# A change to a kernel

A Trainium2 kernel in raw Bass. Each change is traced through the code before it is run; then its result is given, and at the end why.

## The inputs

From the reference program:

~~~python
D_MODEL = 1024
BATCH = 1
SEQ = 1024
DEPTH = 1
DEC_BATCH = 8
DEC_SEQ = 4
PAST_LEN = 1024
PAGE_SIZE = 128
SWA_HEADS = 8
SWA_KV_HEADS = 2
SWA_HEAD_DIM = 64
SWA_GROUP = SWA_HEADS // SWA_KV_HEADS
SWA_WIDTH = SWA_HEADS * SWA_HEAD_DIM
KV_WIDTH = SWA_KV_HEADS * SWA_HEAD_DIM
WINDOW = 128
SWA_SCALE = SWA_HEAD_DIM ** -0.5
CHUNK = 128
CHUNK_GROUPS = 4
CHUNK_GROUP_DIM = 128
CHUNK_WIDTH = CHUNK_GROUPS * CHUNK_GROUP_DIM
MEM_LEN = 256
MEM_HEADS = 4
MEM_HEAD_DIM = 128
MEM_WIDTH = MEM_HEADS * MEM_HEAD_DIM
MEM_SCALE = MEM_HEAD_DIM ** -0.5
N_BRANCH = 3
BRANCH_WIDTH = 512
IN_WIDTH = SWA_WIDTH + 2 * KV_WIDTH + 2 * CHUNK_WIDTH + MEM_WIDTH + N_BRANCH * D_MODEL
PEER_HEADS = 8
PEER_N_KEYS = 128
PEER_N_EXPERTS = PEER_N_KEYS * PEER_N_KEYS
PEER_QUERY_DIM = 256
PEER_HALF = PEER_QUERY_DIM // 2
PEER_TOPK = 16
PEER_BLOCK = 128
EPS = 1e-6
NEG = -1e30
kernel_name = 'gated_chunkmlp_swa_mem_peer_step'
~~~

The reference program's inputs, by name, type and shape:

~~~text
x_prompt: float32 [1, 1024, 1024]
x_sample: float32 [8, 4, 1024]
cache_swa_k: float32 [1, 8, 128, 2, 64]
cache_swa_v: float32 [1, 8, 128, 2, 64]
cache_mem_k: float32 [1, 8, 256, 4, 128]
cache_mem_v: float32 [1, 8, 256, 4, 128]
mem_prompt: float32 [1, 256, 1024]
norm1_g: float32 [1, 1024]
w_in: float32 [1, 1024, 5376]
b_gate: float32 [1, 3, 1024]
swa_sinks: float32 [1, 8]
chunk_norm_g: float32 [1, 512]
chunk_ws: float32 [1, 4, 128, 128]
chunk_bs: float32 [1, 4, 128]
mem_norm_g: float32 [1, 1024]
w_mem_kv: float32 [1, 1024, 1024]
w_branch_out: float32 [1, 3, 512, 1024]
w_out: float32 [1, 1024, 1024]
norm2_g: float32 [1, 1024]
peer_wq: float32 [1, 1024, 2048]
peer_subkeys: float32 [1, 2, 128, 128]
peer_u: float32 [1, 16384, 1024]
peer_v: float32 [1, 16384, 1024]
final_norm_g: float32 [1024]
~~~

## The kernel

This version passes the check below. Parts that the changes do not touch are left out, as marked.

~~~python
from contextlib import ExitStack
import numpy as np
import concourse.bass as bass
from concourse import mybir
F32, U32, BF16 = mybir.dt.float32, mybir.dt.uint32, mybir.dt.bfloat16
ALU = mybir.AluOpType
ACT = mybir.ActivationFunctionType
AX = mybir.AxisListType
P = 128
D = 1024
DC = D // P
PROMPT = 1024
# ... lines 13 to 32 left out
NBR = 3
BC = 4
EPS = 1e-6
NEG = -1e30
PH = 8
K = 16
NK = 128
EXPERTS = NK * NK
PAIRS = PH // 2
SLOTS = PH * K
LOWEST = -3.0e38
STAIRS = ((0, 2, K), (2, 8, 5), (8, K, 1))
STAIR = [sum((min(a, last) - first) * columns for first, last, columns in STAIRS if a > first) for a in range(K + 1)]
CANDS = STAIR[K]
assert all(b < next(c for first, last, c in STAIRS if first <= a < last) for a in range(K) for b in range(K // (a + 1)))
assert CANDS <= NK
FQ, FM, FU = 0, GQ, GQ + MH
FEATS = FU + CG
WK = FU
BLOCKS = FEATS + 1
NB = 4
BATCHES = SLOTS // NB
GROUPS = P // SAMPLE
SMP_BATCHES = BATCHES // GROUPS
TOTAL = BATCHES * PTILES + SMP_BATCHES
UR, VR = 8, 8
GROUP_TILES = ((0,), (1, 2), (3, 4, 5), (6, 7, 8))
NG = len(GROUP_TILES)
WIDEST = 3 * P
WSLOT = DC * 512
FBANKS, NBANKS = 6, 2
def group_of(t):
    return next(g for g, tiles in enumerate(GROUP_TILES) if t in tiles)
def width(t):
    return SAMPLE if t == PTILES else P
def local(t):
    return P * (t - GROUP_TILES[group_of(t)][0])
def tokens(g):
    return sum(width(t) for t in GROUP_TILES[g])
def feed(t):
    return t if t == 0 else t + MT
def tile_of(batch):
    return min(batch // BATCHES, PTILES)
def batch_in_tile(batch):
    return batch - BATCHES * tile_of(batch)
def gate_order(i):
    return (1, 0, 2) if i == 0 else (0, 1, 2)
def front_units(g):
    tiles = GROUP_TILES[g]
    prompt = [t for t in tiles if t < PTILES]
    out = [("load_x", t) for t in tiles] + [("load_mem", m) for m in range(MT)] + [("square", 0), ("scale", 0)] if g == 0 else []
    out += [("turn", feed(t)) for t in tiles]
    if g == 0:
        out += [("square", 1), ("square", 2), ("scale", 1), ("scale", 2)]
    out += [("chunk", t) for t in tiles]
    if g == 0:
        out += [("turn", 1), ("turn", 2)]
    out += [("chunk_norm", t) for t in tiles]
    out += [("block", g, WK + 1 + n) for n in range(CG)]
    out += [("spatial", t) for t in tiles]
    if g == 0:
        out += [("mem_k", m) for m in range(MT)] + [("mem_v", m) for m in range(MT)] + [("mem_turn", m) for m in range(MT)]
    out += [("block", g, n) for n in range(FU)]
    out += [("block", g, WK)]
    for n, t in enumerate(prompt):
        if n == 0:
            out += [("values", x) for x in tiles]
        out += [("scores", t)]
        if g == 0:
            out += [("gate", 0, 0, gate_order(0)[0])]
        out += [("exps", t), ("divide", t)]
        if n:
            out += [("mix", prompt[n - 1])]
        out += [("probs", t)]
    out += [("mix", prompt[-1]), ("keep_k", g)]
    if PTILES in tiles:
        out += [("smp_load", 0), ("knat", 0), ("smp_scores", 0)] + [("smp_mem", b) for b in range(0, 3)]
        out += [("smp_turn", 0)] + [("smp_mem", b) for b in range(3, 6)]
        out += [("smp_soft", 0)] + [("smp_mem", b) for b in range(6, B)]
        out += [("smp_probs", 0), ("smp_mem_turn", 0), ("smp_mem_soft", 0), ("smp_mix", 0), ("smp_mem_probs", 0)]
# ... lines 113 to 119 stand in the diff
    out += [("turn_h", t) for t in tiles]
    if PTILES in tiles:
        out += [("pack_root", 0)]
    out += [("query", g, n) for n in range(2 * PH)]
    return out
def in_place(t, p):
    return starts_group(t) and (t, p) != (0, PAIRS - 1) or group_of(t) == NG - 1
def heads(*h):
    return slice(h[0], h[0] + 1) if h else slice(0, 2)
def choice(x, p, *h):
    return PAIRS * x + p + (1 if (x, p, *h) == (0, 0, 0) else 2)
def key_units(t, p):
    out = [("keys", t, p)] + [("load_q", t, p + 1)] * (p + 1 < PAIRS and not in_place(t, p + 1))
    out += [("first", t, p), ("second", t, p), ("best", t, p), ("found", t, p), ("experts", t, p)]
    return out + [("pack", p)] if t == PTILES else out
def with_first_keys(g):
    out = front_units(g)
    t = GROUP_TILES[g][0]
    tail = 2 * PH - 5
    out, rest = out[:-tail], out[-tail:]
    keys = [[("keys", t, 0)], [("first", t, 0)], [("second", t, 0)], [("best", t, 0)], [("found", t, 0), ("experts", t, 0)]]
    if g == 0:
        keys[1:] = [[(kind, t, 0, 0)] for kind in ("first", "second", "best")] + [[(kind, t, 0, 0) for kind in ("found", "experts")]
                   + [(kind, t, 0, 1) for kind in ("first", "second", "best", "found", "experts")]]
    if g + 1 < NG:
        tiles = GROUP_TILES[g + 1]
        keys += [[("load_x", x) for x in tiles], [], [("square", feed(x)) for x in tiles], [], [("scale", feed(x)) for x in tiles]]
    for n, u in enumerate(rest):
        out += (keys[n] if n < len(keys) else []) + [u]
    return out
def starts_group(t):
    return t == GROUP_TILES[group_of(t)][0]
def costs(u):
    kind = u[0]
    W = tokens(u[1]) if kind in ("block", "gate", "query") else P
    column = 1.7e-3
    if kind in ("block", "query"):
        return DC * W * column, 0.0
    if kind == "gate":
        return (DC + BC) * W * column, W * 2.8e-3
    return dict(turn=(2.0, 1.4), values=(2.0, 0), chunk=(7.0, 0), spatial=(1.2, 1.4), scores=(5.2, 7.3), probs=(6.0, 1.4), mix=(5.4, 0.6),
                out=(7.0, 0.7), turn_h=(2.0, 0), keys=(2.0, 0), scale=(0, 1.8), chunk_norm=(0, 1.6), divide=(0, 4.2), norm_h=(0, 2.2),
                first=(0, 3.2), second=(0, 3.8), best=(0, 2.7), found=(0, 2.8), experts=(0, 3.5), knat=(0.5, 0), smp_scores=(9.0, 0),
                smp_turn=(1.0, 1.5), smp_soft=(0, 1.0), smp_probs=(1.5, 0), smp_mix=(9.0, 0.5), smp_mem=(3.6, 0), smp_mem_turn=(0.5, 0.6),
                smp_mem_soft=(0, 0.7), smp_mem_probs=(0.5, 0), smp_mem_mix=(3.6, 0), smp_mem_out=(0, 0.8)).get(kind, (0.05, 0.0))
def waits_a_step(u):
    kind, n = u[0], u[1:]
    if kind == "square" and n[0] not in (1, 2):
        return [("load_x", n[0] if n[0] == 0 else n[0] - MT)]
    if kind == "chunk":
        return [("turn", feed(n[0]))]
    if kind == "block" and n[1] in (0, WK + 1):
        return [("turn", feed(GROUP_TILES[n[0]][-1]))]
    if kind == "scores":
        return [("block", group_of(n[0]), WK)]
    if kind == "gate" and n[1] == 0:
        g = n[0]
        last = max(t for t in GROUP_TILES[g] if t < PTILES)
# ... lines 178 to 184 stand in the diff
        return [("query", group_of(n[0]), 3)]
    if kind == "knat":
        return [("smp_load", 0)]
    if kind == "smp_scores":
        return [("knat", 0)]
    if kind == "smp_mem" and n[0] >= 2:
        return [("smp_mem", n[0] - 2)]
    before = dict(scale="square", turn="scale", spatial="chunk_norm", exps="scores", probs="divide", mix="probs", square_h="out",
                  turn_h="norm_h", smp_turn="smp_scores", smp_soft="smp_turn", smp_probs="smp_soft",
                  smp_mix="smp_probs", smp_mem_soft="smp_mem_turn", smp_mem_probs="smp_mem_soft").get(kind)
    if kind == "square_h":
        return [("out", n[0], 1)]
    if kind == "smp_mem_turn":
        return [("smp_mem", B - 1)]
    if kind == "smp_mem_mix":
        return [("smp_mem_probs", 0)] + [("smp_mem_mix", n[0] - 2)] * (n[0] >= 2)
    return [(before, *n)] if before else []
DOTS, TENSOR_ROW, VECTOR_ROW = 5.6, 1.95, 1.35
def best_split(tensor, vector):
    return min((max(tensor + (NB - r) * TENSOR_ROW, vector + r * VECTOR_ROW), r) for r in range(len(VECTOR_SETS)))
VECTOR_SETS = ((), (0,), (0, 2), (0, 1, 2))
def spread_out(units, first, others):
    steps = len(others)
    room = 10.0
    while True:
        out, rows, where = [[] for _ in range(steps)], [0] * steps, {}
        over, n, at = [0.0, 0.0], 0, iter(units)
        u = next(at, None)
        for n in range(steps):
            load = [over[0], over[1] + DOTS]
            for w in others[n]:
                load = [load[k] + costs(w)[k] for k in range(2)]
            while u is not None and n < steps - 1:
                if n < max([0] + [where[w] + 1 for w in waits_a_step(u) if w in where] + [e - first for e in not_ahead_of(u)]):
                    break
                more = [load[k] + costs(u)[k] for k in range(2)]
                if best_split(*more)[0] > room + 1.5 and any(costs(u)[k] > 0.1 for k in range(2)):
                    break
                load = more
                out[n].append(u)
                where[u] = n
                u = next(at, None)
            rows[n] = best_split(*load)[1]
            ends = [load[0] + (NB - rows[n]) * TENSOR_ROW, load[1] + rows[n] * VECTOR_ROW]
            over = [max(0.0, e - room) for e in ends]
        if u is None:
            return out, rows, room
        room += 0.1
def not_ahead_of(u):
    if u[0] == "keys" and u[1] and starts_group(u[1]):
        return [BATCHES * (u[1] - 1) + BATCHES // PAIRS * (PAIRS - 1) - 3]
    if u[0] in ("chunk", "scores") and u[1] and starts_group(u[1]):
        return [FIRST_KEYS[group_of(u[1]) - 1][1 if u[0] == "chunk" else LAST_IN_PLACE[group_of(u[1]) - 1]]]
    if u[0] == "load_hb" and starts_group(u[1]) and u[1] >= 2:
        return [BATCHES * (u[1] - 1) + 6]
    return []
def key_steps(g):
    tiles = GROUP_TILES[g]
    start = BATCHES * tiles[0]
    pairs = [(t, p) for t in tiles for p in range(PAIRS) if (t, p) != (tiles[0], 0)]
    spans, end = [], None
    for t, p in reversed(pairs):
        due = BATCHES * t + (0 if t == PTILES else BATCHES // PAIRS * p) - 4
        if starts_group(t) and 0 < g < NG - 1:
            due = min(due, BATCHES * t + 5 * p - 1)
        end = due if end is None else min(due, end)
        length = 4 if (t, p) == pairs[0] else 5 if g == NG - 1 or t and starts_group(t) else 8
        spans.append((t, p, max(end - length, start), end))
        end -= length
    at = {}
    for t, p, begin, end in reversed(spans):
        units = key_units(t, p)
        for k, u in enumerate(units):
            n = begin + (end - begin) * k // (len(units) - 1)
            if u[0] == "keys" and p == 0 and not in_place(t, p):
                at.setdefault(n - 1, []).append(("load_q", t, 0))
            at.setdefault(n, []).append(u)
    return at
FIRST_KEYS = [{p: n for n, us in key_steps(g).items() for kind, t, p in us if kind == "keys" and t == GROUP_TILES[g][0]}
              for g in range(NG - 1)]
LAST_IN_PLACE = [max(p for p in range(PAIRS) if in_place(tiles[0], p)) for tiles in GROUP_TILES]
def build_steps():
    steps, rows = [], []
    units = with_first_keys(0)
    at = units.index(("experts", 0, 0, 1)) + 1
    steps += [(None, [u]) for u in units[:at]]
    left = units[at:]
    for g, tiles in enumerate(GROUP_TILES):
        first = BATCHES * tiles[0]
        end = TOTAL if tiles[-1] == PTILES else BATCHES * (tiles[-1] + 1)
        keys = key_steps(g)
        fixed = [[] for _ in range(first, end)]
        fixed[0] += left
# ... lines 278 to 283 stand in the diff
        steps += [(first + n, fixed[n] + spread[n]) for n in range(len(fixed))]
        rows += split
    steps.append((TOTAL, []))
    return steps, [() if tile_of(n) == PTILES else VECTOR_SETS[rows[min(n + 1, TOTAL - 1)]] for n in range(TOTAL)]
STEPS, ON_VECTOR = build_steps()
def on_vector(batch):
    return ON_VECTOR[batch]
VECTOR_ROWS, TENSOR_ROWS = [0], [0]
for _s in range(TOTAL * NB):
    _v = _s % NB in on_vector(_s // NB)
    VECTOR_ROWS.append(VECTOR_ROWS[-1] + _v)
    TENSOR_ROWS.append(TENSOR_ROWS[-1] + (not _v))
UNITS = [u for _, us in STEPS for u in us]
assert len(UNITS) == len(set(UNITS))
CHOICES = [u for u in UNITS if u[0] in ("keys", "first", "second", "best", "found", "experts")]
assert CHOICES == sorted(CHOICES, key=lambda u: u[1:])
def spots(u):
    kind, n = u[0], u[1:]
    if kind == "turn":
        return [("turn", n[0], h) for h in range(2)]
    if kind == "scores":
        return [("scores", n[0], k) for k in range(4)] + [("mscores", n[0], k) for k in range(2)]
    if kind == "probs":
        return [("probs", n[0], kv, h) for kv in range(KV) for h in halves(n[0])] + [("mprobs", n[0], k) for k in range(2)]
    if kind == "mix":
        return [("mix", n[0]), ("mmix", n[0])]
    if kind == "smp_scores":
        return [(kind, kv, k) for kv in range(KV) for k in range(2)]
    if kind == "smp_probs":
        return [(kind, k) for k in range(2)]
    if kind in ("smp_mem", "smp_mem_mix"):
        return [(kind,)] if n[0] == B - 1 else []
    if kind == "gate":
        return [("gate", *n), ("proj", *n)]
    if kind == "turn_h":
        return [("nturn", n[0], h) for h in range(2)]
    if kind in ("block", "values", "chunk", "spatial", "mem_k", "mem_v", "mem_turn", "out", "query", "keys"):
        return [u]
    if kind in ("knat", "smp_turn", "smp_mix", "smp_mem_turn", "smp_mem_probs"):
        return [(kind,)]
    return []
def halves(t):
    return (0, 1) if t else (1,)
SPOT = {name: n for n, name in enumerate(name for u in UNITS for name in spots(u))}
EARLY = sum(len(spots(u)) for n, us in STEPS if n is None for u in us)
TURN = [n % FBANKS if n < EARLY else NBANKS + (n - EARLY) % (FBANKS - NBANKS) for n in range(len(SPOT))]
# ... lines 330 to 335 stand in the diff
    return 16 * sum(not in_place(x, p) for m in range(g + 1) for x in GROUP_TILES[m])
def weight_loads():
    out = []
    for g, tiles in enumerate(GROUP_TILES):
        end = tiles[-1]
        out += [(("vc", g), ("chunk", end)), (("u", g), ("block", g, WK + CG))]
        if g == 0:
            out += [(("mem", 0), ("mem_k", 1)), (("mem", 1), ("mem_v", 1))]
        out += [(("q", g), ("block", g, 3)), (("mq", g), ("block", g, 7)), (("kv", g), ("values", end))]
        out += [(("d", g, k), ("gate", g, *divmod(2 * k + (k > 0), NBR))) for k in range(DC * NBR // 2)]
        out += [(("o", g, h), ("out", end, h)) for h in range(2)]
        out += [(("wq", g, r), ("query", g, 4 * r + 3)) for r in range(4)]
    return out
LOADS = weight_loads()
LOAD = {what: n for n, (what, _) in enumerate(LOADS)}
FREED = {u: n for n, (_, u) in enumerate(LOADS)}
PARTS = [2 if what[0] == "kv" else 1 for what, _ in LOADS]
SLOTS_W = 6
FIRST_SLOTS = (4, 5, 2, 3, 0, 1)
WIDE = LOAD["wq", 0, 3] + 1
def w_slot(n):
    return (n - WIDE) % 2 if n >= WIDE else FIRST_SLOTS[(n - WIDE + 2) % SLOTS_W]
def w_next(n):
    same = [m for m in range(n + 1, min(n + SLOTS_W + 1, len(LOADS))) if w_slot(m) == w_slot(n)]
    return same[0] if same else None
def w_count(n):
    return 16 * sum(PARTS[m] for m in range(n + 1) if w_slot(m) == w_slot(n))
XBUF = {0: 0, 1: 1, 2: 2}
for _g, _tiles in enumerate(GROUP_TILES):
    for _k, _t in enumerate(_tiles):
        XBUF[feed(_t)] = _k
FEEDS = len(XBUF)
def x_before(n):
    same = [m for m in range(n + 1) if XBUF[m] == XBUF[n]]
    return same[-2] if len(same) > 1 else None, len(same)
def offset(n):
    return n * P if n <= MT else local(n - MT)
def rows_of(n):
    return SAMPLE if n == feed(PTILES) else P
def norm_root(t):
    return t
def tile_end(t):
    return NB * (BATCHES * (t + 1) if t < PTILES else TOTAL)
class Steps:
    def __init__(self, eng, sem):
        self.eng, self.sem, self.n, self.last = eng, sem, 0, None
    def add(self, ins, signal=None, value=None):
        if signal is None:
            self.n += 1
            signal, value = self.sem, self.n
        self.last = (signal, value)
        return ins.then_inc(signal, 1)
    def settle(self):
        if self.last:
            self.eng.wait_ge(*self.last)
def build(nc, t):
    ctx = ExitStack()
    with ctx:
        def sem(name):
            return ctx.enter_context(nc.semaphore(name))
        ps = ctx.enter_context(nc.psum_tensor("ps", [P, 8, 512], F32))
        def keep(name, *shape, dt=F32):
            whole = (slice(None),) * (1 + len(shape))
            return ctx.enter_context(nc.sbuf_tensor(f"{name}_sb", [P, *shape], dt))[whole]
        ident, idents, codes = keep("ident", P), keep("idents", SAMPLE), keep("codes", 3, K)
        iota16 = codes[:, 1, :]
        norm1_col, mem_norm_col = keep("norm1_col", DC), keep("mem_norm_col", DC)
        chunk_g, chunk_b = keep("chunk_g", CW), keep("chunk_b", CG, P)
        ws_T, ws_T_smp = keep("ws_T", CG, P), keep("ws_T_smp", CG, SAMPLE)
        gate_b, sinks, smp_sinks = keep("gate_b", DC * NBR), keep("sinks", HEADS), keep("smp_sinks", KV)
        bias = keep("bias", 2 * P)
        norm2_g, final_g, subT = keep("norm2_g", D), keep("final_g", D), keep("subT", 2, NK)
        u_ring, v_ring = keep("u_ring", 2, NB, D), keep("v_ring", 2, NB, D)
        h_buf, diag = keep("h_buf", 2, D), keep("diag", 2, NB, P)
        fold = u_ring[:, 0, 0, :]
        n2_cur = ps[:, 2:2 + NBANKS, :].rearrange("p a n -> p (a n)")
        w_ring = keep("w_ring", 2, WSLOT)
        xnT = keep("xnT", DC, WIDEST)
        feats = keep("feats", FEATS, WIDEST)
        k_T, v_nat = keep("k_T", P + WIDEST), keep("v_nat", 4, KVW)
# ... lines 416 to 441 left out
        def at(first, *shape, dt=F32):
            n = int(np.prod(shape)) // (2 if dt == BF16 else 1)
            assert first + n <= 6144
            a = area[:, first:first + n]
# ... lines 446 to 469 left out
        n2 = [at(first, D) for first in (1536, 2560, 4224)]
# ... lines 471 to 528 left out
        def w_part(what, first, *shape):
            n = int(np.prod(shape))
            k = w_slot(LOAD[what])
            a = (w_ring[:, k, :] if k < 2 else (u_ring, v_ring)[k // 2 - 1][:, k % 2].rearrange("p j d -> p (j d)"))[:, first:first + n]
# ... lines 533 to 536 left out
        def _(sp):
# ... lines 538 to 558 left out
            def load_x(x):
                n, g = feed(x), group_of(x)
# ... lines 561 to 592 left out
            def load_cache(n):
                src = t["mk_cache_T"] if n < B else t["mv_cache"]
                send(cache[:, n % 2, :], src[n % B], cache_in[n % 2])
            def smp_load(_):
                sp.wait_ge(f_mm, upto("mmix", PTILES - 1))
                send(kcT, t["k_cache_T"], smp_in)
                send(cv, t["v_cache"], smp_in)
                send(smp_bias, t["smp_bias"], smp_in)
                for n in range(2):
                    load_cache(n)
            def make_knat(_):
                sp.wait_ge(*gone("knat"))
                send(t["k_prompt"], knat[:, 0, :], stored)
                send(t["k_sample_new"], knat[0:SAMPLE, 1, :], stored)
            def smp_mem(b):
                if b < B - 1:
                    sp.wait_ge(cache_done, b + 1)
                else:
                    sp.wait_ge(f_mm, upto("smp_mem"))
                load_cache(b + 2)
            def smp_mem_mix(b):
                if B + b + 2 < 2 * B:
                    sp.wait_ge(cache_done, B - 1 + b + 1)
                    load_cache(B + b + 2)
            def load_hb(x):
                k = local(x) // P
                if starts_group(x):
                    if x >= 2:
                        sp.wait_ge(y_stored[x % 2], 16 * (x // 2))
                    send(h_new(x), t["x"][x * P:x * P + width(x), :], h_in[x % 2])
                else:
                    sp.wait_ge(f_mm, upto("proj", group_of(x), DC - 1, NBR - 1))
                    send(h_new(x), t["x"][x * P:x * P + width(x), :], hb_in[k])
            def square_h(x):
                if not starts_group(x):
                    sp.wait_ge(*gone("out", x, 1))
                    send(t["y"][x * P:x * P + width(x), :], h_new(x), h_stored[local(x) // P])
            def query(g, n):
                p, k = divmod(n, 4)
                if k < 3 or all(in_place(x, p) for x in GROUP_TILES[g]):
                    return
                sp.wait_ge(*gone("query", g, n))
                for m, x in enumerate(GROUP_TILES[g]):
                    if in_place(x, p):
                        continue
                    if (x - 4, p) in Q_LOAD:
                        sp.wait_ge(q_in, 16 * (Q_LOAD[x - 4, p] + 1))
                    send(q_rows(x, p).rearrange("p (k n) -> p k n", k=4)[:, :, 0:width(x)], q_buf[p][:, m, :, 0:width(x)], q_stored[p])
            def load_q(x, p):
                sp.wait_ge(q_stored[p], q_count(group_of(x), p))
                sp.wait_ge(f_mm, upto("keys", *divmod(KEYS_DONE[x, p] - 1, PAIRS)))
                send(qT[:, :, 0:width(x)], q_rows(x, p).rearrange("p (k n) -> p k n", k=4)[:, :, 0:width(x)], q_in)
            def pack_root(_):
                sp.wait_ge(h_rooted, TILES)
                for q in range(1, GROUPS):
                    send(root_h[q * SAMPLE:(q + 1) * SAMPLE, PTILES:TILES], root_h[0:SAMPLE, PTILES:TILES], packed)
            def pack(p):
                sp.wait_ge(chosen, choice(PTILES, p))
                part = slice(p * SAMPLE, (p + 1) * SAMPLE)
                send(i_packed[part, :], i_all[0:SAMPLE, PTILES % 2, part], packed)
                send(g_packed[part, :], g_all[0:SAMPLE, PTILES % 2, part], packed)
            def load_h(x):
                k = local(x) // P
                sp.wait_ge(h_stored[k], h_stores(group_of(x), k))
                if x >= 2:
                    sp.wait_ge(y_stored[x % 2], 16 * (x // 2))
                for q in range(GROUPS if x == PTILES else 1):
                    send(h_buf[q * SAMPLE:q * SAMPLE + width(x), x % 2, :], t["y"][x * P:x * P + width(x), :], h_in[x % 2])
            def store_y(x):
                sp.wait_ge(y_ready, x + 1)
                send(t["y"][x * P:x * P + width(x), :], h_buf[0:width(x), x % 2, :], y_stored[x % 2])
            def expert(n):
                if n == TOTAL:
                    store_y(PTILES)
                elif batch_in_tile(n) == 5 and n > BATCHES:
                    store_y(tile_of(n) - 1)
            DO = dict(load_x=load_x, load_mem=load_mem, values=values, chunk_norm=chunk_norm, mem_k=mem_k, mem_v=mem_v,
                      smp_load=smp_load, knat=make_knat, smp_mem=smp_mem, smp_mem_mix=smp_mem_mix, load_hb=load_hb,
                      square_h=square_h, query=query, load_q=load_q, pack_root=pack_root, pack=pack, load_h=load_h)
            for n, units in STEPS:
# ... lines 673 to 680 stand in the diff
                        load_w(0)
                    if u == ("load_mem", 1):
# ... lines 683 to 688 stand in the diff
                    if u in FREED and w_next(FREED[u]) is not None:
                        sp.wait_ge(f_mm, upto(*spots(u)[-1]))
                        load_w(w_next(FREED[u]))
                    if u == ("keep_k", 0):
                        for name in ("k", "v"):
                            send(t[f"{name}_sample_old"], t[f"{name}_cache_rows"][:, T:WINDOW, :], stored)
            sp.wait_ge(mem_stored, 16 * MT)
            sp.wait_ge(vc_stored, 16)
            sp.wait_ge(stored, 16 * (6 + MT))
            sp.wait_ge(y_stored[0], 16 * 5)
            sp.wait_ge(y_stored[1], 16 * 4)
        @block.tensor
        def _(pe):
            mm, tr = nc.tensor.matmul, nc.tensor.transpose
            def wait_w(what):
                pe.wait_ge(w_in[w_slot(LOAD[what])], w_count(LOAD[what]))
            def turn(n):
                R = rows_of(n)
                pe.wait_ge(x_scaled, n + 1)
                for h in range(2):
                    pe.wait_ge(*free("turn", n, h))
                    for c in range(4):
                        at_c = (4 * h + c) * P
                        last = tr(bank("turn", n, h)[:, c * P:c * P + R], x_buf[0:R, XBUF[n], at_c:at_c + P], ident[0:R, 0:R])
                    last.then_inc(f_mm, 1)
            def project(g, n):
                W = tokens(g)
                if n == WK:
                    wait_w(("kv", g))
                    w = w_part(("kv", g), 0, DC, P)
                else:
                    kind = "q" if n < FM else "mq" if n < FU else "u"
                    wait_w((kind, g))
                    w = w_part((kind, g), 0, 4, DC, P)[:, n % 4 if n < FU else n - WK - 1]
                if n == 0:
                    pe.wait_ge(*gone("turn", feed(GROUP_TILES[g][-1]), 1))
                pe.wait_ge(*free("block", g, n))
                for c in range(DC):
                    last = mm(bank("block", g, n)[:, 0:W], w[:, c, :], xnT[:, c, 0:W], start=c == 0, stop=c == DC - 1)
                last.then_inc(f_mm, 1)
            def values(x):
                R, W = width(x), slice(local(x), local(x) + width(x))
                w = w_part(("kv", group_of(x)), DC * P, DC, P)
                pe.wait_ge(*free("values", x))
                for c in range(DC):
                    last = mm(bank("values", x)[0:R, 0:KVW], xnT[:, c, W], w[:, c, :], start=c == 0, stop=c == DC - 1)
                last.then_inc(f_mm, 1)
            def chunk(x):
                R, W, g = width(x), slice(local(x), local(x) + width(x)), group_of(x)
                wait_w(("vc", g))
                pe.wait_ge(*gone("turn", feed(x), 1))
                w = w_part(("vc", g), 0, DC, CW)
                pe.wait_ge(*free("chunk", x))
                for c in range(DC):
                    last = mm(bank("chunk", x)[0:R, :], xnT[:, c, W], w[:, c, :], start=c == 0, stop=c == DC - 1)
                last.then_inc(f_mm, 1)
            def spatial(x):
                R, k = width(x), local(x) // P
                if x == 0:
                    pe.wait_ge(made, 2)
                pe.wait_ge(c_ready, x + 1)
                pe.wait_ge(*free("spatial", x))
                for c in range(CG):
                    w = ws_T[:, c, :] if R == P else ws_T_smp[0:SAMPLE, c, :]
                    last = mm(bank("spatial", x)[:, c * P:c * P + R], vc[0:R, k, c * P:(c + 1) * P], w, start=True, stop=True)
                last.then_inc(f_mm, 1)
            def mem_k(m):
                wait_w(("mem", 0))
                if m == 0:
                    pe.wait_ge(*gone("turn", MT, 1))
                w = w_part(("mem", 0), 0, DC, MW)
                W = slice(offset(1 + m), offset(1 + m) + P)
                pe.wait_ge(*free("mem_k", m))
                for c in range(DC):
                    last = mm(bank("mem_k", m), xnT[:, c, W], w[:, c, :], start=c == 0, stop=c == DC - 1)
                last.then_inc(f_mm, 1)
            def mem_v(m):
                wait_w(("mem", 1))
                w = w_part(("mem", 1), 0, DC, MW)
                W = slice(offset(1 + m), offset(1 + m) + P)
# ... lines 769 to 778 left out
            def scores(x):
                g, W = group_of(x), slice(local(x), local(x) + P)
# ... lines 781 to 925 left out
            def gate(g, i, j):
                k, W = NBR * i + j, tokens(g)
                wait_w(("d", g, k // 2))
                w = w_part(("d", g, k // 2), 0, 2, DC + BC, P)[:, k % 2]
                if i == 0 and j == 0:
                    pe.wait_ge(*gone("mix", max(x for x in GROUP_TILES[g] if x < PTILES)))
                    if g == NG - 1:
# ... lines 933 to 935 left out
                elif i == 0:
                    pe.wait_ge(*gone("mmix", max(x for x in GROUP_TILES[g] if x < PTILES)))
                    if g == NG - 1:
                        pe.wait_ge(*gone("smp_mem_mix"))
                pe.wait_ge(*free("gate", g, i, j))
                for c in range(DC):
                    last = mm(bank("gate", g, i, j)[:, 0:W], w[:, c, :], xnT[:, c, 0:W], start=c == 0, stop=c == DC - 1)
# ... lines 943 to 948 left out
            def out(x, half):
                R, W, g = width(x), slice(local(x), local(x) + width(x)), group_of(x)
# ... lines 951 to 977 left out
            def keys(x, p):
# ... lines 979 to 981 left out
                if in_place(x, p):
                    pe.wait_ge(*gone("query", group_of(x), 4 * p + 3))
# ... lines 984 to 991 left out
            def expert(n):
# ... lines 993 to 996 left out
                if x == PTILES:
                    first, final = batch_in_tile(n) == 0, n == TOTAL - 1
                    if first:
                        pe.wait_ge(sum_taken, x)
                    for half in range(2):
                        for j in range(NB):
# ... lines 1003 to 1005 left out
                            last = mm(ps[j * M:(j + 1) * M, half, :], diag[:, n % 2, j, 0:M],
                                      v_ring[:, n % 2, j, half * 512:(half + 1) * 512], start=first, stop=final)
# ... lines 1008 to 1028 left out
            DO = dict(turn=turn, block=project, values=values, chunk=chunk, spatial=spatial, mem_k=mem_k, mem_v=mem_v,
                      mem_turn=mem_turn, scores=scores, probs=probs, mix=mix, knat=make_knat, smp_scores=smp_scores,
                      smp_turn=smp_turn, smp_probs=smp_probs, smp_mix=smp_mix, smp_mem=smp_mem, smp_mem_turn=smp_mem_turn,
                      smp_mem_probs=smp_mem_probs, smp_mem_mix=smp_mem_mix, gate=gate, out=out, turn_h=turn_h,
                      query=query, keys=keys)
            for n, units in STEPS:
                for u in units:
                    if u[0] in DO:
                        DO[u[0]](*u[1:])
# ... lines 1038 to 1040 left out
        def _(act):
# ... lines 1042 to 1075 left out
            def chunk(x):
                R, k, g = width(x), local(x) // P, group_of(x)
# ... lines 1078 to 1093 left out
            def exps(x):
# ... lines 1095 to 1100 left out
                if x == GROUP_TILES[NG - 1][0]:
                    act.wait_ge(vc_stored, 16)
                if x == GROUP_TILES[group_of(x)][0]:
                    act.wait_ge(f_mm, upto("spatial", GROUP_TILES[group_of(x)][-1]))
# ... lines 1105 to 1124 left out
            def keep_k(g):
                if g < NG - 1:
# ... lines 1127 to 1161 left out
            def gate(g, i, j):
                k, W = NBR * i + j, tokens(g)
                act.wait_ge(f_mm, upto("gate", g, i, j))
                if k >= 2:
                    act.wait_ge(*gone("proj", g, *divmod(k - 2, NBR)))
                if g == 0 and k == 0:
                    act.wait_ge(halved, 1)
                A.add(fn(sig[:, k % 2, 0:W], bank("gate", g, i, j)[:, 0:W], ACT.Tanh, bias=gate_b[:, k:k + 1], scale=0.5),
                      *left("gate", g, i, j))
# ... lines 1171 to 1186 left out
            def query(g, n):
                (p, k), tiles = divmod(n, 4), GROUP_TILES[g]
                act.wait_ge(f_mm, upto("query", g, n))
                full = sum(width(x) == P for x in tiles)
                A.add(fn(q_buf[p][:, 0:full, k, :], bank("query", g, n)[:, 0:full * P].rearrange("p (m n) -> p m n", m=full), ACT.Copy),
                      *(left("query", g, n) if full == len(tiles) else ()))
                if full < len(tiles):
# ... lines 1194 to 1233 left out
            DO = dict(square=square, block=project, values=values, chunk=chunk, mem_k=mem_k, mem_v=mem_v, exps=exps,
                      probs=probs, mix=mix, keep_k=keep_k, knat=make_knat, smp_scores=smp_scores, smp_soft=smp_soft,
                      smp_probs=smp_probs, smp_mem=smp_mem, smp_mem_soft=smp_mem_soft, smp_mem_probs=smp_mem_probs,
                      gate=gate, square_h=square_h, turn_h=turn_h, query=query, keys=keys, found=found)
            for n, units in STEPS:
                ahead = n is not None and n >= BATCHES * GROUP_TILES[-1][0]
# ... lines 1240 to 1243 left out
                for u in units:
                    if u[0] in DO:
                        DO[u[0]](*u[1:])
# ... lines 1247 to 1249 left out
        def _(dve):
# ... lines 1251 to 1272 left out
            def turn(n):
                R, W = rows_of(n), slice(offset(n), offset(n) + rows_of(n))
                col = mem_norm_col if 1 <= n <= MT else norm1_col
                if n > MT and group_of(n - MT):
                    dve.wait_ge(f_mm, upto("query", group_of(n - MT) - 1, 2 * PH - 1))
# ... lines 1278 to 1281 left out
            def chunk_norm(x):
                R, k = width(x), local(x) // P
                if x == 0:
# ... lines 1285 to 1287 left out
                    for first, last, columns in STAIRS:
                        V.add(v.tensor_scalar(codes[:, 0, first:last], iota16[:, first:last], float(columns),
                                              float(STAIR[first] - first * columns), ALU.mult, ALU.add))
# ... lines 1291 to 1294 left out
            def spatial(x):
                R, W, g = width(x), slice(local(x), local(x) + width(x)), group_of(x)
# ... lines 1297 to 1314 left out
            def scores(x):
# ... lines 1316 to 1319 left out
                if x and starts_group(x):
                    g = group_of(x)
# ... lines 1322 to 1411 left out
            def gate(g, i, j):
                k, W = NBR * i + j, tokens(g)
                if i == 0 and j == gate_order(i)[1 if g == 0 else 0]:
                    V.settle()
                    dve.wait_ge(f_mm, upto("mmix", max(x for x in GROUP_TILES[g] if x < PTILES)))
                dve.wait_ge(*gone("gate", g, i, j))
                dve.wait_ge(f_mm, upto("proj", g, i, j))
                a = bank("proj", g, i, j)[:, 0:W]
                if j == gate_order(i)[0]:
                    V.add(v.scalar_tensor_tensor(merged[:, i, 0:W], sig[:, k % 2, 0:W], 1.0, a, ALU.add, ALU.mult), *left("proj", g, i, j))
                else:
# ... lines 1423 to 1426 left out
                    V.add(ins, *((sums_ready, DC * g + i + 1) if j == gate_order(i)[-1] else ()))
            def out(x, half):
# ... lines 1429 to 1431 left out
                else:
                    dve.wait_ge(hb_in[k], h_stores(group_of(x), k))
# ... lines 1434 to 1444 left out
            def first(x, p, *h):
# ... lines 1446 to 1597 left out
            DO = dict(scale=scale, turn=turn, chunk_norm=chunk_norm, spatial=spatial, mem_turn=mem_turn, scores=scores,
                      divide=divide, probs=probs, mix=mix, smp_turn=smp_turn, smp_soft=smp_soft, smp_mix=smp_mix,
                      smp_mem_turn=smp_mem_turn, smp_mem_soft=smp_mem_soft, smp_mem_out=smp_mem_out, gate=gate, out=out,
                      norm_h=norm_h, first=first, second=second, best=best, found=found, experts=experts)
            for n, units in STEPS:
                if n is not None:
                    expert(n)
                for u in units:
                    if u[0] in DO:
                        DO[u[0]](*u[1:])
        @block.gpsimd
        def _(pool):
# ... lines 1610 to 1623 left out
            def gather_u(n, half):
# ... lines 1625 to 1631 left out
                elif half == 0 and x < PTILES and b % (BATCHES // PAIRS) == 0:
                    pool.wait_ge(chosen, choice(x, b // (BATCHES // PAIRS)))
# ... lines 1634 to 1668 left out
def kernel(x_prompt, x_sample, cache_swa_k, cache_swa_v, cache_mem_k, cache_mem_v, mem_prompt,
# ... lines 1670 to 1685 left out
    o = np.cumsum([0, qw, KVW, KVW, CW, CW, MW, NBR * D])
# ... lines 1687 to 1692 left out
    gates = np.stack([blocks(w_g[:, j * D:(j + 1) * D]) for j in range(NBR)], 1)
    outs = np.stack([blocks(br[j]) for j in range(NBR)], 1)
    w_d = np.concatenate([gates, outs], 3).reshape(DC * NBR, P, DC + BC, P)
# ... lines 1696 to 1707 left out
    arrays = dict(
# ... lines 1709 to 1715 left out
        gate_b=A(b_gate)[0].reshape(NBR, DC, P).transpose(2, 1, 0).reshape(P, DC * NBR),
# ... lines 1717 to 1748 left out
~~~

## The check

Each version is built for the chip and then run in the instruction-level simulator with its race detector on. The run must end, and the outputs must be finite and agree with the reference within bounds. A version can fail by a data race, a semaphore race, a deadlock, NaN or inf, wrong values, a read of memory that it has not written, or a refusal by the build. The simulator fills memory that was never written with NaN and refuses most reads of bytes that still belong to an earlier tile.

## Change 1, to the kernel above

~~~diff
--- before.py
+++ after.py
@@ -113,7 +113,7 @@
         out += [("smp_mem_mix", b) for b in range(B)]
         out += [("smp_mem_out", 0)]
     out += [("gate", g, i, j) for i in range(DC) for j in gate_order(i)][1 if g == 0 else 0:]
-    out += [("load_hb", t) for t in tiles if g or not starts_group(t)]
+    out += [("load_hb", t) for t in tiles if not starts_group(t)]
     out += [("out", t, half) for half in range(2) for t in tiles]
     out += [("square_h", t) for t in tiles]
     out += [("norm_h", t) for t in tiles]
@@ -178,7 +178,8 @@
         return [[("mix", last)] + [("smp_mix", 0)] * (g == NG - 1), [("spatial", GROUP_TILES[g][-1])],
                 [("mix", last)] + [("smp_mem_out", 0)] * (g == NG - 1)][n[2]]
     if kind == "out":
-        return [("gate", group_of(n[0]), DC - 1, NBR - 1)] + [("load_hb", t) for t in GROUP_TILES[group_of(n[0])]]
+        return [("gate", group_of(n[0]), DC - 1, NBR - 1)] + [("load_hb", t) for t in GROUP_TILES[group_of(n[0])]
+                                                                      if not starts_group(t)]
     if kind == "query":
         return [("turn_h", GROUP_TILES[n[0]][-1])]
     if kind == "keys" and n[1] == 0:
@@ -278,6 +279,9 @@
         left = []
         for t in tiles[1:]:
             fixed[BATCHES * (t - 1) + 6 - first].append(("load_h", t))
+        if g and g + 1 < NG:
+            t = GROUP_TILES[g + 1][0]
+            fixed[BATCHES * (t - 1) + 6 - first].append(("load_hb", t))
         for n, us in keys.items():
             fixed[n - first] += us
         spread, split, room = spread_out(with_first_keys(g + 1) if g + 1 < NG else [], first, fixed)
@@ -330,6 +334,7 @@
 TAKEN = [TURN[:n].count(TURN[n]) for n in range(len(SPOT))]
 def upto(*name):
     return SPOT[name] + 1
+LAST_GATES = [("gate", g, DC - 1, gate_order(DC - 1)[-1]) for g in range(NG)]
 Q_LOAD = {u[1:]: n for n, u in enumerate(u for u in UNITS if u[0] == "load_q")}
 KEYS_DONE = {u[1:]: sum(w[0] == "keys" for w in UNITS[:n]) for n, u in enumerate(UNITS) if u[0] == "load_q"}
 def q_count(g, p):
@@ -673,8 +678,11 @@
                 if n is not None:
                     expert(n)
                 for u in units:
-                    if u[0] in DO:
+                    if u[0] in DO and not (u[0] == "load_hb" and not starts_group(u[1])):
                         DO[u[0]](*u[1:])
+                    if u in LAST_GATES:
+                        for x in GROUP_TILES[u[1]][1:]:
+                            load_hb(x)
                     if u == ("load_x", 0):
                         for name, a in FIRST.items():
                             send(a, t[name], first_in)
@@ -683,6 +691,7 @@
                         for n_w in range(1, SLOTS_W):
                             load_w(n_w)
                     if u == ("mix", 0):
+                        load_hb(1)
                         load_hb(0)
                         for name, a in CONSTS.items():
                             send(a, t[name], consts_in)
~~~

### Trace

1. Hunks, in order.
 - `front_units`: the group's first tile loses its `load_hb` unit; only later tiles keep one.
 - `waits_a_step`: `out` no longer waits a step for the first tile's `load_hb`.
 - `build_steps`: groups 1 and 2 get a fixed `("load_hb", t)` at step `BATCHES * (t - 1) + 6`, for t = 3 and t = 6.
 - `LAST_GATES`: new list of `("gate", g, 7, 2)`.
 - SP loop: `load_hb` of later tiles is skipped at its own unit and issued after the last gate unit. Touches `h_new(x)`, `hb_in`.
 - SP at `("mix", 0)`: `load_hb(1)` goes ahead of `load_hb(0)`. Touches `h_new(1)`, `h_in[1]`.

2. Is every tile loaded exactly once? Starts are 0, 1, 3, 6. Tiles 0 and 1 load at `("mix", 0)`; 3 and 6 load through `DO`, since the skip needs `not starts_group(u[1])`. After `LAST_GATES`, `GROUP_TILES[u[1]][1:]` gives nothing for group 0, then 2, then 4 and 5, then 7 and 8. Nine tiles, each once. `UNITS` stays unique because the first tiles' units are gone from `front_units`.

3. Do the indices of the fixed list hold? BATCHES is 128/4 = 32. Group 1 has first 32 and end 96, so t = 3 lands at step 70, index 38 of 64. Group 2 has first 96 and end 192, so t = 6 lands at 166, index 70 of 96. Both are in range. `with_first_keys` cuts a tail of 11 queries, untouched by the removal. `load_hb` has no entry in `spots`, so each `f_mm` number follows the new unit order on every engine alike.

4. Can the early load overwrite a tile still in its slot? `load_hb(3)` runs `sp.wait_ge(y_stored[x % 2], 16 * (x // 2))`, that is `y_stored[1]` >= 16, the store of tile 1. SP issues that store in `expert(69)`, since batch 5 of tile 2 gives `store_y(1)`. Step 70 comes after it. `load_hb(6)` needs `y_stored[0]` >= 48: tiles 0, 2 and 4. `store_y(4)` is at n = 165, one step before 166. The Trainium skill's DMA page says a full completion count means the data has landed; these waits ask for full multiples of 16 in a one-store-at-a-time chain. Both slots are free when written.

5. Can the early load confuse `h_in`? By parity the loads are 0, 2, 4, 6, 8 and 1, 3, 5, 7. Within a parity, each load from x = 2 on waits for the store of x - 2, which itself follows use of that tile. `load_h(2)` is at 38, `load_h(4)` at 102, `load_h(5)` at 134, `load_h(7)` at 198. Two loads do not fill one count together. `load_hb(1)` and `load_hb(0)` use different semaphores, so swapping their order changes no count.

6. Is `h_new(1)` free at `("mix", 0)`? There is no `y_stored` wait for x < 2, and none is needed for earlier tiles of that slot: tile 1 is its first. `h_buf` comes from its own `keep("h_buf", 2, D)`. Whether a left-out front unit of group 0 borrows slot 1 as scratch cannot be seen. `load_hb(0)` already writes slot 0 unguarded at this same place.

7. Does moving the later tiles' loads change their protection? The wait stays `upto("proj", group_of(x), DC - 1, NBR - 1)`, and the last of `gate_order(7)` is 2, so the proj waited on belongs to that same gate unit. Formerly those loads followed the gate directly: cost 0.05 and no printed step wait. The new spot merely precedes the `FREED` load of `("d", g, 11)`, freed by divmod(23, 3) = (7, 2), which waits for the same `f_mm` value. No new cycle arises.
 The region's previous store must also be done. `load_h(2)` waits `h_stored[1]` at step 38, before x = 4; `load_h(4)` and `load_h(5)` wait at 102 and 134, before 7 and 8 provided group 3's last gate lies later. Step 9 places it.

8. Could `out(3, ...)` now be scheduled before step 70? The old edge forced it later; now only the cost model does. That matters because DVE would wait for `h_in[1]` while SP had not reached the load, and SP's path includes waits on DVE and PE progress.
 Group 2 has W = 384: 24 gates of 7.8, 13 blocks of 5.2, attention about 50, the rest about 37, so roughly 342 of tensor time and 80 of vector time before `out`. After it come about 131 tensor and 32 vector. `scores` of tile 3 may not precede step 41. With dense keys over 32 to 46 and lighter keys to 84, `room` must rise to about 12 for all to fit in 63 steps. The gates then end near step 80, past 70.

9. The same question for `out(6, ...)` and step 166. W = 288: gates 141, sample work 80, attention 33, the rest about 88, so about 341 tensor and 65 vector before `out`; about 111 and 27 after it. Keys of tile 3 fill 96 to 110, a gap follows, then eight-step pairs run to 180. Trading rows by `TENSOR_ROW` against `VECTOR_ROW`, room 10 yields about 530 units of the 584 needed, so `room` settles a little above 10. About 74% of the work precedes `out`, which lands near step 170. The last gate near 169 also supports step 7. The margin is a few steps, and this is an estimate, not an exact run of `spread_out`.

10. How sharp is that edge? Had `out(6)` come before tile 4 finished at about 160, DVE would wait for a load that needs `y_stored[0]` >= 48, which needs DVE. A few steps of error around 166 is milder: by then SP needs only `y_ready` of tile 4, from DVE steps already past, plus freed-weight waits.

11. Group 1's `out(1)` lies in steps 0 to 31 or later than `("mix", 0)`, which is a step with n = None, so the load is always issued first.

12. Weighing. Every store-before-load and semaphore count closes on a printed wait. The riskiest new access is the load of tile 6 into `h_buf` slot 0 at step 166, closed by `sp.wait_ge(y_stored[x % 2], 16 * (x // 2))` after `store_y(4)` at 165. Left open are a deadlock if the scheduler puts `out(6)` well before 166, and hidden scratch use of slot 1 at `("mix", 0)`. Neither is supported by the printed lines. The forecast is a pass.

Verdict before the run: it passes the check (chance of passing: 79 in 100).

### Result

The version deadlocked.

~~~text
DeadlockException: Deadlock detected!
simulate(): machine quiescent with 13 timeline(s) still parked — deadlock:
  Core 0: DVE waits for SP, SP waits for PE, PE waits for ACT, ACT waits for DVE.
  Core 0: DVE is stuck at I-16595 (EventSemaphore, just before kernel.py:1444): h_in0 (Sem165) is 48 and must be >= 64. SP I-450 (DMACopy, kernel.py:544) would add 16, but comes 7 instructions after I-437, where SP is stuck; 4 more instructions would add to it.
  Core 0: SP is stuck at I-437 (DMACopy, kernel.py:544): f_mm (Sem100) is 518 and must be >= 519. PE I-5909 (Matmult, kernel.py:965) would add 1, but comes 13 instructions after I-5893, where PE is stuck; 39 more instructions would add to it.
  Core 0: PE is stuck at I-5893 (Matmult, kernel.py:1034): diags (Sem186) is 339 and must be >= 340. ACT I-9771 (Activation, kernel.py:1226) would add 1, but comes 1 instruction after I-9770, where ACT is stuck; 371 more instructions would add to it.
  Core 0: ACT is stuck at I-9770 (EventSemaphore, just before kernel.py:1226): c4_ready (Sem185) is 159 and must be >= 160. DVE I-16608 (TensorTensor, kernel.py:1566) would add 1, but comes 8 instructions after I-16595, where DVE is stuck; 104 more instructions would add to it.
  Core 0: PL is stuck at I-23962 (RegisterMove, just before kernel.py:1646): dots (Sem183) is 640 and must be >= 642. DVE I-16602 (TensorScalarPtr, kernel.py:1557) would add 1, but comes 5 instructions after I-16595, where DVE is stuck; 415 more instructions would add to it.
~~~

## Trying a fix

Step 10 names this deadlock. DVE's `h_in0`, 48 of 64, lacks tile 6; SP sits at `f_mm` 518, before that load; `c4_ready` 159 of 160 leaves tile 4 unfinished. Repair `not_ahead_of`: `out` must inherit the removed `load_hb` edge, for tiles 3 and 6 alike.

~~~diff
--- before.py
+++ after.py
@@ -237,6 +237,6 @@
     if u[0] in ("chunk", "scores") and u[1] and starts_group(u[1]):
         return [FIRST_KEYS[group_of(u[1]) - 1][1 if u[0] == "chunk" else LAST_IN_PLACE[group_of(u[1]) - 1]]]
-    if u[0] == "load_hb" and starts_group(u[1]) and u[1] >= 2:
-        return [BATCHES * (u[1] - 1) + 6]
+    if u[0] == "out" and starts_group(u[1]) and u[1] >= 2:
+        return [BATCHES * (u[1] - 1) + 7]
     return []
 def key_steps(g):
~~~

`out` of tiles 3 and 6 can now start no earlier than steps 71 and 167, one step after their fixed loads at 70 and 166. Tile 4 has then finished and its store was issued at 165. The old edges gave the same floor, so space in the schedule should suffice. The remaining risk is the later tiles' loads: they may now precede tile 6's load and meet an earlier use of their buffers in left-out lines. Chance of passing: 85 in 100.

The patched version passed the check.

The run confirms that the deadlock is gone and shows no second fault in the simulator; the patched version was not run on a chip. The patch cures the fault: `out(3, 0)` and `out(6, 0)` cannot be placed before 71 and 167. It restores the old floor, so it gives up no part of the change, only earlier placements of `out` and of the units behind it. The floor is one step above what the order needs: fixed units stand first in their step, so `out` in step 166 itself would also come behind the load. No run tested the later tiles' loads or the `("mix", 0)` swap alone.

## Why change 1 failed

Across in-order streams, a wait must not stand ahead of work that the producer's own stream needs before it reaches the producer. The rule follows from the code and the message. Before the change, the bound on starting tiles' `load_hb` and its edge to `out` kept this order; `spread_out` asks only about units it places. A chip would hang too: the Trainium skill's page on debugging hangs lists unsatisfiable waits as a cause.

The trace in hindsight. The forecast of the trace was wrong. Step 9 asked the right question and closed it with an estimate: `out` "lands near step 170", margin "a few steps". The message puts DVE near step 160. Its "last gate near 169" falls with it, since `out` still comes at least a step after that gate, so it gave step 7 no support. Nothing printed enforced 166. Seeing the bound in `not_ahead_of` go dead, or working `spread_out` through with the printed `costs`, would have shown the exposure.

Step 10 described the harsher case rightly but took a small error for "milder", because SP needs only an old `y_ready` "plus freed-weight waits". Waits on PE are not harmless, since PE's path runs through ACT back to DVE. SP in fact stopped before it reached the `y_stored` wait of the load: it waited for `f_mm` 519, which a matmul in the left-out lines of PE's `out` raises. So the closing link is not the one that step 10, or the try that calls it this deadlock, names. Step 12 said that the printed lines did not support this deadlock; they left it open. Step 7 says that the later tiles' loads formerly followed the gate directly. That is false: the starting tile's `load_hb` stood between, and for groups 2 and 3 its bound of 70 or 166 held them as well. Neither the change nor the patch keeps that bound on them. Step 8's tile 3 did get past, as DVE's progress shows, and the patch now bounds it instead of leaving it to cost. Step 12's worry about scratch use of slot 1 is not what the message reports, and the patched version passes with that load in place.

To carry over. When a producer unit is moved from a cost-driven schedule to a fixed step, check that an explicit lower bound still holds every consumer behind the unit, in that step or a later one, and that old bounds keyed on the moved unit are still consulted; an estimated landing step is no substitute.
